# A change to a kernel

A Trainium2 kernel in Tile. Each change is traced through the code before it is run; then its result is given, and at the end why.

## The inputs

From the reference program:

~~~python
D_MODEL = 1024
BATCH = 1
SEQ = 512
DEPTH = 1
CTX_LEN = 256
GRID_W = 64
CHUNK = 64
N_DIR = 2
GLA_HEADS = 4
GLA_DK = 64
GLA_DV = 128
GLA_RANK = 16
GLA_TAU = 16.0
GLA_QK = GLA_HEADS * GLA_DK
GLA_V = GLA_HEADS * GLA_DV
GDN_HEADS = 4
GDN_DK = 128
GDN_DV = 128
GDN_QK = GDN_HEADS * GDN_DK
GDN_V = GDN_HEADS * GDN_DV
CONV_K = 3
CONV_CH = 2 * GDN_QK + GDN_V
EPS = 1e-6
SPLIT_SIZES = (GLA_QK, GLA_QK, GLA_V, GLA_V, N_DIR * GLA_RANK,
               GDN_QK, GDN_QK, GDN_V, GDN_V, N_DIR * GDN_HEADS, N_DIR * GDN_HEADS,
               2 * D_MODEL)
D_IN = sum(SPLIT_SIZES)
DEPTH_2 = 2
HEAD_DIM = 64
NSA_HEADS = 4
NSA_KV_HEADS = 1
CMP_LEN = 32
CMP_STRIDE = 16
CMP_HIDDEN = 128
SEL_BLOCK = 64
SEL_TOP = 16
NSA_WINDOW = 512
MLA_HEADS = 4
MLA_Q_RANK = 256
MLA_KV_RANK = 128
MLA_NOPE = 64
MLA_ROPE = 32
MLA_V = 64
ROPE_THETA = 10000.0
SWA_HEADS = 8
SWA_KV_HEADS = 1
SWA_WINDOW = 128
REL_BUCKETS = 32
REL_MAX_DIST = 512
N_BIAS_HEADS = NSA_HEADS + SWA_HEADS
NEG = -1e30
def setup_inputs(seed=0):
    out = dict(first_inputs(seed))
    for name, value in second_inputs(seed + 1).items():
        if name != "x":
            out[name + "_2"] = value
    return out
def setup_inputs(seed=0):
    import zlib
    import numpy as np
    out = dict(_drawn_inputs(seed))
    spreads = {}
    factors = {'c_ctx': 2.693,
     'gla_ub': 5.999,
     'gla_onorm': 4.464,
     'gdn_onorm': 4.427,
     'b_gate': 4.251,
     'mla_q_norm_2': 3.016,
     'swa_sinks_2': 6.147}
    for name, (base, spread) in spreads.items():
        noise = np.random.default_rng([zlib.crc32(name.encode()), seed]).standard_normal(out[name].shape)
        drawn = base * np.exp(spread * noise) if base else spread * noise
        out[name] = __import__('jax').numpy.asarray(drawn.astype(out[name].dtype))
    for name, factor in factors.items():
        out[name] = (out[name] * factor).astype(out[name].dtype)
    return out
~~~

## The kernel

This version passes the check below. Parts that the changes do not touch are left out, as marked.

~~~python
import math
from contextlib import ExitStack
from itertools import zip_longest
import numpy as np
import concourse.bass as bass
import concourse.tile as tile
from concourse import mybir
F32 = mybir.dt.float32
F32R = mybir.dt.float32r
I32 = mybir.dt.int32
AF = mybir.ActivationFunctionType
ALU = mybir.AluOpType
AX = mybir.AxisListType
PSUM = bass.MemoryType.PSUM
DRAM = bass.MemoryType.DRAM
P = 128
D = 1024
KT = D // P
T = 512
TC = 256
TA = T + TC
NT = T // P
NTC = TC // P
EPS = 1e-6
NEG = -1e30
X0 = TC
def const_tables():
    c = {}
    s, t = np.arange(P)[:, None], np.arange(64)[None, :]
    m = s % 64
    c["mx_f"] = np.where(t < m, 0.0, -NEG)
    c["mx_b"] = np.where(t > m, 0.0, -NEG)
    c["mn_f"] = np.where(m <= t, 0.0, NEG)
    c["mn_b"] = np.where(m >= t, 0.0, NEG)
    t = np.arange(P)[None, :]
    c["blk2"] = m // 32 == np.arange(2)[None]
    return {k: np.ascontiguousarray(v, np.float32) for k, v in c.items()}
def const_tables_gla():
    c = {}
    s, t = np.arange(P)[:, None], np.arange(P)[None, :]
    c["diag2"] = 2.0 * np.eye(P)
    for m in (64, 32, 16, 8, 4, 2, 1):
        c[f"gl{m}"] = (s // (2 * m) == t // (2 * m)) & (s // m != t // m)
    return {k: np.ascontiguousarray(v, np.float32) for k, v in c.items()}
def const_tables_tri():
    c = {}
    s, t = np.arange(P)[:, None], np.arange(P)[None, :]
    same = s // 64 == t // 64
    c["tri_f"] = same & (s <= t)
    c["tri_b"] = same & (s >= t)
    c["tri_a"] = same
    return {k: np.ascontiguousarray(v, np.float32) for k, v in c.items()}
def t5_bucket(d):
    d = np.maximum(d, 0)
    large = 16 + (np.log(np.maximum(d, 1).astype(np.float32) / np.float32(16))
                  / np.float32(math.log(512 / 16)) * np.float32(16)).astype(np.int32)
    return np.where(d < 16, d, np.minimum(large, 31))
# ... lines 58 to 79 left out
    return {k: np.ascontiguousarray(v, np.float32) for k, v in c.items()}, hot
def packed(tables):
    at, n = {}, 0
    for name, v in tables.items():
        at[name] = (n, v.shape[1])
        n += v.shape[1]
    return at, n
TABLES = (const_tables(), *const_tables_2(), const_tables_gla(), const_tables_tri())
BANKS = {
    "sb": "CC", "mm": "A", "sm": "EBBE", "cm0": "ACCC", "cm1": "CCC", "tr": "D", "f": "B", "b": "C", "o": "DD",
    "g": "EE", "st": "EBCCDE", "s": "B", "ot": "C", "oo": "DE", "nv": "AA", "nk": "DC", "nc": "BDACEE",
    "nq": "B", "ng": "AAACE", "lq": "A", "lk": "A", "gb": "AABBCCDE", "sq": "A", "mp": "BA", "gp": "A",
    "lx": "AE", "ly": "B", "gt": "BD", "fa": "A", "fb": "A", "fc": "A", "mt": "BBDD", "ga": "A", "sn": "BBE",
    "on": "C", "no": "D", "sc": "ED", "oc": "EAE", "sl": "B", "ol": "C", "lo": "AD", "ro": "ABBADEBB"
}
class K:
    def __init__(self, tc, ins, ctx):
        self.tc, self.nc, self.ins, self.ctx = tc, tc.nc, ins, ctx
        self.n = 0
        self.flip = 0
        self.split_on = "PVV"
        self.step = 256
        self.tables = {}
        self.turn = {}
    def pool(self, name, bufs=1, space=None, stack=None, side=None):
        kw = {} if space is None else {"space": space}
        if side:
            kw["side"] = side
        return (stack or self.ctx).enter_context(self.tc.tile_pool(name=name, bufs=bufs, **kw))
    def t(self, pool, shape, dt=F32, tag=None, bufs=None):
        self.n += 1
        kw = {} if bufs is None else {"bufs": bufs}
        return pool.tile(list(shape), dt, tag=tag or f"t{self.n}", name=f"{tag or 't'}_{self.n}", **kw)
    def one(self, stack, shape, dt=F32, side=None):
        self.n += 1
        return self.t(self.pool(f"p{self.n}", stack=stack, side=side), shape, dt)
    def ps(self, name="sm"):
        self.turn[name] = self.turn.get(name, -1) + 1
        tags = BANKS[name]
        tag = tags[self.turn[name] % len(tags)]
        return self.t(self.psum, [P, 512], F32, tag=tag, bufs=1 + (tag in "ABC"))
    def load_tables(self, which, stack=None, side=None, rows=P, t=None):
        at, n = packed(TABLES[which])
        if t is None:
            t = self.t(self.pool(f"tables{which}", stack=stack, side=side), [P, n], F32)
        self.nc.sync.dma_start(t[:rows], self.ins[f"const{which}"][:rows])
        self.tables.update({name: t[:, a:a + m] for name, (a, m) in at.items()})
    def const(self, name):
        return self.tables[name]
def mm(k, out, lhsT, rhs, start=True, stop=True, **kw):
    return k.nc.tensor.matmul(out, lhsT, rhs, start=start, stop=stop, **kw)
def tr(k, out, in_):
    return k.nc.tensor.transpose(out, in_, k.ident[:in_.shape[0], :in_.shape[0]])
def flat(ap):
    names = " ".join(f"d{i}" for i in range(len(ap.shape)))
    return ap.rearrange(f"{names} -> ({names})") if len(ap.shape) > 1 else ap
def bc(ap, shape):
    return ap.to_broadcast(shape)
def split(k, raw, hi, lo):
    k.nc.scalar.copy(hi, raw)
    k.flip += 1
    eng = k.nc.gpsimd if k.split_on[k.flip % len(k.split_on)] == "P" else k.nc.vector
    eng.tensor_tensor(lo, raw, hi.bitcast(F32), op=ALU.subtract)
class Weights:
    def __init__(self, k, src, pieces, kt=KT, width=P, home=None):
        w = src.rearrange("(kt p) n -> p kt n", p=P)
        self.per = max(1, 512 // width)
        self.tiles = []
        gaps, at0 = [], 0
        for at, n in sorted((at, n) for _, n, at in pieces) + [(width, 0)]:
            if at > at0:
                gaps.append((at0, at))
            at0 = at + n
        for k0 in range(0, kt, self.per):
            n = min(self.per, kt - k0)
            raw = k.t(k.wpool, [P, n, width], F32, tag="wraw", bufs=k.w_bufs)
            hi, lo = home[k0 // self.per] if home else [k.t(k.wpool, [P, n, width], F32R, tag=tag, bufs=k.w_bufs)
                                                        for tag in ("whi", "wlo")]
            for g0, g1 in gaps:
                k.nc.gpsimd.memset(raw[:, :, g0:g1], 0.0)
            for col, m, at in pieces:
                k.nc.sync.dma_start(raw[:, :, at:at + m], w[:, k0:k0 + n, col:col + m])
            split(k, raw, hi, lo)
            self.tiles.append((hi, lo))
    def __call__(self, kt, c0, n):
        return [x[:, kt % self.per, c0:c0 + n] for x in self.tiles[kt // self.per]]
def three(k, out, a, b, first, last):
    (ahi, alo), (bhi, blo) = a, b
    mm(k, out, ahi, bhi, start=first, stop=False)
    mm(k, out, ahi, blo, start=False, stop=False)
    mm(k, out, alo, bhi, start=False, stop=last)
def project(k, w, h, n=T, c0=0, tag="mm", step=None):
    ps = k.ps(tag)
    h = [x if isinstance(x, list) else [x[:, kt] for kt in range(x.shape[1])] for x in h]
    m = len(h[0])
    step = step or k.step
    for a in range(0, n, step):
        b = min(a + step, n)
        for kt in range(m):
            three(k, ps[:, a:b], w(kt, c0, P), [x[kt][:, a:b] for x in h], kt == 0, kt == m - 1)
    return ps[:, :n]
def by_tokens(k, w, h, tt, n, ps):
    for kt in range(KT):
        three(k, ps[:, :n], [x[:, kt, tt * P:tt * P + P] for x in h], w(kt, 0, n), kt == 0, kt == KT - 1)
    return ps[:, :n]
def power(k, out, x, scale, eps):
    nc = k.nc
    nc.vector.tensor_scalar(out, x, scale, eps, op0=ALU.mult, op1=ALU.add)
    nc.gpsimd.tensor_tensor(out, out, k.mhalf[:out.shape[0], :out.shape[1]], op=ALU.pow)
def rms_rows(k, pool, x, n, tag):
    nc = k.nc
    junk = k.t(pool, [P, n], F32, tag="junk", bufs=2)
    ss = k.t(pool, [P, 1], F32, tag=tag + "ss", bufs=4)
    nc.scalar.activation(junk, x, AF.Square, accum_out=ss)
    r = k.t(pool, [P, 1], F32, tag=tag + "r", bufs=4)
    power(k, r, ss, 1.0 / n, EPS)
    return r
def setup(k):
    nc = k.nc
    k.cpool = k.pool("consts")
    k.dram = k.pool("dram", space=DRAM)
    k.psum = k.pool("psum", space=PSUM)
    k.wpool = k.pool("w")
    k.w_bufs = 4
    k.ident = k.t(k.cpool, [P, P], F32)
    k.mhalf = k.t(k.cpool, [P, 32], F32)
    nc.vector.memset(k.mhalf, -0.5)
    k.ones = k.t(k.cpool, [P, P], F32)
    nc.vector.memset(k.ones, 1.0)
def load_vectors(k, stack):
    nc, ins, pool = k.nc, k.ins, k.cpool
    first = [("c", "c", 8), ("c_ctx", "c_ctx", 8)]
    rows = [("b_mod", "b_mod", 24), ("norm_g", "norm_g", 8),
            ("b_gate", "b_gate", 16), ("gla_ub", "gla_ub", 4),
            ("q_norm", "mla_q_norm_2", 4), ("kv_norm", "mla_kv_norm_2", 2),
            ("gla_onorm", "gla_onorm", 1), ("gdn_onorm", "gdn_onorm", 1)]
    k.vec = {}
    tmp = k.pool("vec", stack=stack, side="right")
    def columns(names, queue):
        total = sum(n for _, _, n in names)
        st = k.t(tmp, [P, P])
        out = k.t(pool, [P, total])
        a = 0
        for name, src, n in names:
            queue.dma_start(st[a:a + n], flat(ins[src]).rearrange("(b p) -> b p", p=P))
            k.vec[name] = out[:, a:a + n]
            a += n
        ps = k.ps("st")
        tr(k, ps[:, :total], st[:total])
        nc.vector.tensor_copy(out, ps[:, :total])
        return out
    nc.scalar.dma_start(k.ident, ins["ident"])
    k.vec["cc"] = columns(first, nc.scalar)
    yield
    k.conv = columns([("conv", "gdn_conv", 108)], nc.gpsimd).rearrange("p (a b) -> p a b", b=12)
    columns(rows, nc.gpsimd)
    k.bgate2 = k.t(pool, [P, 16])
    nc.vector.tensor_scalar(k.bgate2, k.vec["b_gate"], 0.5, None, op0=ALU.mult)
    yield
def modulate(k, hx, hc, lhs, tab, tri, room):
    nc, ins = k.nc, k.ins
    V, A, G = nc.vector, nc.scalar, nc.gpsimd
    room = [r.rearrange("p a b c -> p (a b c)")[:, i:i + D] for r in room for i in range(0, r[0].size(), D)]
    with ExitStack() as es:
        vectors = load_vectors(k, es)
        next(vectors)
        pre = k.pool("pre", stack=es, side="right")
        xres = k.t(pre, [P, NT, D], F32)
        cres = k.t(pre, [P, NTC, D], F32)
        for dst, src, n in ((cres, ins["ctx"][0], NTC), (xres, ins["x"][0], NT)):
            for a in range(0, n, 2):
                nc.scalar.dma_start(dst[:, a:a + 2], src[a * P:(a + 2) * P].rearrange("(t p) d -> p t d", p=P))
        xT = k.t(pre, [P, KT, T], F32)
        cT = k.t(pre, [P, KT, TC], F32)
        sc = k.t(pre, [P, 16], F32)
        A.activation(sc, k.vec["cc"], AF.Tanh, scale=0.5)
        V.scalar_tensor_tensor(sc, sc, 1.0, k.vec["cc"], op0=ALU.add, op1=ALU.mult)
        wide = k.t(pre, [P, KT, 32], F32)
        G.memset(wide, 0.0)
        V.tensor_scalar(wide[:, :, 0:2], sc.rearrange("p (v kt) -> p kt v", v=2), 0.5, None, op0=ALU.mult)
        G.tensor_copy(lhs, wide[:, :, 0:2])
        next(vectors)
        mod = [(k.ps("mm")) for _ in range(2)]
        for j in range(2):
            for kt in range(0, KT, 2):
                for u in range(2):
                    w = room[(8 * j + kt + u) % len(room)].rearrange("p (a n) -> p a n", a=2)
                    c = u * D + 512 * j
                    nc.sync.dma_start(w, ins["w_mod"][0, kt * P:(kt + 2) * P, c:c + 512].rearrange("(a p) n -> p a n", p=P))
                    for a in range(2):
                        mm(k, mod[j][32 * u:32 * u + 32], wide[:, kt + a], w[:, a], kt + a == 0, kt + a == KT - 1)
        k.load_tables(4, t=tri)
        k.load_tables(0, t=tab)
        for src, n, dst in ((cres, NTC, cT), (xres, NT, xT)):
            for tt in range(n):
                r = rms_rows(k, pre, src[:, tt], D, "x")
                V.tensor_scalar(src[:, tt], src[:, tt], r, None, op0=ALU.mult)
            for kt in range(KT):
                ps = k.ps("st")
                for tt in range(n):
                    tr(k, ps[:, tt * P:(tt + 1) * P], src[:, tt, kt * P:(kt + 1) * P])
                (V.tensor_copy if kt % 2 else A.copy)(dst[:, kt], ps[:, :n * P])
        for j in range(2):
            modsb = k.t(pre, [64, 512], F32)
            V.tensor_copy(modsb, mod[j][:64])
            ps = k.ps("st")
            for b in range(4):
                tr(k, ps[:, b * 64:(b + 1) * 64], modsb[:, b * P:(b + 1) * P])
            half = ps[:, :256].rearrange("p (b u r) -> p u b r", b=4, u=2)
            bmod = k.vec["b_mod"][:, :16].rearrange("p (u b) -> p u b", u=2)[:, :, 4 * j:4 * j + 4]
            cols = k.t(pre, [P, 2, 2, 4], F32)
            for v in range(2):
                V.tensor_tensor(cols[:, v], half[:, :, :, v], bmod, op=ALU.add)
                V.scalar_tensor_tensor(cols[:, v, 1], cols[:, v, 1], 1.0, k.vec["norm_g"][:, 4 * j:4 * j + 4],
                                       op0=ALU.add, op1=ALU.mult)
            for v, src, (hi, lo) in ((1, cT, hc), (0, xT, hx)):
                for b in range(4):
                    kt = 4 * j + b
                    shift, scale = (cols[:, v, u, b:b + 1] for u in range(2))
                    A.activation(hi[:, kt], src[:, kt], AF.Identity, scale=scale, bias=shift)
                    V.tensor_scalar(src[:, kt], src[:, kt], scale, shift, op0=ALU.mult, op1=ALU.add)
                    (G if v or b == 3 else V).tensor_tensor(lo[:, kt], src[:, kt], hi[:, kt].bitcast(F32), op=ALU.subtract)
def silu2(k, out, x, tmp=None):
    tmp = out if tmp is None else tmp
    k.nc.scalar.activation(tmp, x, AF.Tanh, scale=0.5)
    k.nc.vector.scalar_tensor_tensor(out, tmp, 1.0, x, op0=ALU.add, op1=ALU.mult)
def first_block(k, es):
    spill = {n: k.t(k.dram, [m, P, T], F32) for n, m in (("ma", 8), ("bg", 4), ("mb", 8))}
    spill["gt"] = k.t(k.dram, [2, 512], F32)
    win = k.ins["w_in"][0]
    em = ExitStack()
    with ExitStack() as e0:
        rq = k.t(k.cpool, [P, NT, 4], F32)
        op = k.pool("o", stack=e0, side="right")
        with ExitStack() as e1:
            hx = [k.one(e1, [P, KT, T], F32R) for _ in range(2)]
            big = k.pool("fb", stack=e1)
            tab = k.t(big, [P, packed(TABLES[0])[1]])
            s = {"kn": k.t(big, [P, 6, 4, P], F32), "v": k.t(big, [P, 6, 4, P], F32),
                 "kc": k.t(big, [P, 4, TC], F32), "kq": k.t(big, [P, 4, 8, P], F32), "rq": rq}
            oa = k.t(op, [P, NT, 4, P], F32, tag="o", bufs=1)
            with ExitStack() as e2:
                hc = [k.one(e2, [P, KT, TC], F32R) for _ in range(2)]
                tri = k.one(e2, [P, 3 * P])
                lhs = k.t(big, [P, KT, 2], F32)
                modulate(k, hx, hc, lhs, tab, tri, [s[n] for n in ("kn", "v", "kq")])
                with ExitStack() as e3:
                    bias_rows(k, e3)
                cp = k.pool("conv", stack=e2)
                with ExitStack() as e3:
                    k.load_tables(3, e3, side="right")
                    lp = k.pool("gla", stack=e3, side="right")
                    gates = small_block(k, big, lp, win, hx, hc)
                    gla(k, lp, win, hx, hc, gates, oa, 0)
                    convs(k, cp, win, hx, hc, 0, s)
                    gla(k, lp, win, hx, hc, gates, oa, 1)
                convs(k, cp, win, hx, hc, 1, s)
            gp = k.pool("gdnp", stack=e0, side="right")
            gc = k.pool("gdnc", stack=e1, side="right")
            fp = k.pool("fill", stack=e1)
            ya = [k.one(e1, [P, 4, T], F32R) for _ in range(2)]
            k.split_on = "VP"
            gla_out(k, fp, win, hx, oa, ya)
            ob = k.t(op, [P, NT, 4, P], F32, tag="o", bufs=1)
            Ls = [k.t(gp, [P, 4, 6, 64], F32, tag="L", bufs=2) for _ in range(2)]
            AT = [gdn_scores(k, gp, gates, pp, s, Ls) for pp in range(2)]
            TT = [gdn_inverses(k, gp, gc, gates, d, Ls[d]) for d in range(2)]
            gdn_chains(k, gp, gc, gates, s, TT, AT, ob)
            gdn_gates(k, fp, win, hx, spill)
            yb = gdn_gated(k, gp, gc, ob, rq, spill)
            fillers(k, fp, win, hx, lhs, ya, spill)
        k.h = [k.one(es, [P, KT, T], F32R) for _ in range(2)]
        x = k.t(k.pool("x", stack=es), [P, NT, D], F32)
        k.lpool = k.pool("layer", stack=es)
        k.nc.sync.dma_start(x, k.ins["x"][0].rearrange("(t p) d -> p t d", p=P))
        k.split_on = "V"
        finish = merge(k, em, yb, spill, x)
    finish()
    k.split_on = "PV"
    em.close()
    return x
def residual_gate(k, pool, lhs, spill):
    nc = k.nc
    ps = k.ps("mm")
    for kt in range(KT):
        for j in range(2):
            w = k.t(k.wpool, [P, 512], F32, tag="wraw", bufs=k.w_bufs)
            nc.sync.dma_start(w, k.ins["w_mod"][0, kt * P:(kt + 1) * P, 2 * D + 512 * j:2 * D + 512 * j + 512])
            mm(k, ps[32 * j:32 * j + 2], lhs[:, kt], w, kt == 0, kt == KT - 1)
    y, bias = (k.t(pool, [P, T], F32, tag="fill", bufs=2) for _ in range(2))
    for j in range(2):
        nc.sync.dma_start(bias[32 * j:32 * j + 1], k.ins["b_mod"][0:1, 2 * D + 512 * j:2 * D + 512 * j + 512])
        nc.vector.tensor_tensor(y[32 * j:32 * j + 1], ps[32 * j:32 * j + 1], bias[32 * j:32 * j + 1], op=ALU.add)
        nc.sync.dma_start(spill["gt"][j:j + 1], y[32 * j:32 * j + 1])
def gdn_gates(k, pool, win, hx, spill):
    nc = k.nc
    for b in range(4):
        y = k.t(pool, [P, T], F32, tag="fill", bufs=2)
        silu2(k, y, project(k, Weights(k, win, [(3104 + P * b, P, 0)]), hx, T, tag="fa"))
        nc.sync.dma_start(spill["bg"][b], y)
def fillers(k, pool, win, hx, lhs, ya, spill):
    nc = k.nc
    for b in range(16):
        if b == 12:
            residual_gate(k, pool, lhs, spill)
        y = k.t(pool, [P, T], F32, tag="fill", bufs=2)
        ps = project(k, Weights(k, win, [(3632 + P * b, P, 0)]), hx, T, tag="fb")
        nc.scalar.activation(y, ps, AF.Tanh, bias=k.bgate2[:, b:b + 1], scale=0.5)
        if b < 8:
            if b % 2 == 0:
                w = Weights(k, k.ins["w_gla_out"][0], [(P * b, 256, 0)], kt=4, width=256)
            ps = project(k, w, ya, T, b % 2 * P, tag="fc")
            nc.vector.scalar_tensor_tensor(y, y, 1.0, ps, op0=ALU.add, op1=ALU.mult)
            nc.sync.dma_start(spill["ma"][b], y)
        else:
            nc.sync.dma_start(spill["mb"][b - 8], y)
def rows_out(k, mT, src, home, done, after=None):
    w = Weights(k, src, [(0, 512, 0)], width=512)
    ps = [k.ps("ro") for _ in range(NT)]
    for tt in range(NT):
        by_tokens(k, w, mT, tt, 512, ps[tt])
    w = Weights(k, src, [(512, 512, 0)], width=512, home=[[x[:, None] for x in h] for h in home])
    for tt in range(NT):
        done(tt, 0, ps[tt])
    for tt in range(NT + 1):
        if tt < NT:
            ps = k.ps("ro")
            by_tokens(k, w, mT, tt, 512, ps)
        if tt and after:
            after(tt - 1)
        if tt < NT:
            done(tt, 512, ps)
def gdn_gated(k, pool, small, ob, rq, spill):
    nc = k.nc
    V, A, G = nc.vector, nc.scalar, nc.gpsimd
    out = {}
    for half in (1, 0):
        hi = k.t(pool, [P, 1536], F32R, tag="L", bufs=2)[:, :D].rearrange("p (h n) -> p h n", h=4)
        lo = k.t(pool, [P, 4, 256], F32R, tag=("lt", "X")[half], bufs=1)
        ys = k.t(pool, [P, 6, 256], F32, tag=("TT", "row")[half], bufs=2 - half)[:, :4]
        nc.sync.dma_start(ys, spill["bg"][:, :, 256 * half:256 * half + 256].rearrange("h p n -> p h n"))
        for i in (2, 3) if half else (1, 0):
            ss, r2 = (k.t(small, [P, 4], F32, tag=tag, bufs=2) for tag in ("oss", "or2"))
            V.tensor_tensor(r2, rq[:, i], rq[:, i], op=ALU.mult)
            for h in range(4):
                junk = k.t(small, [P, 256], F32, tag="Y", bufs=2)[:, :P]
                A.activation(junk, ob[:, i, h], AF.Square, accum_out=ss[:, h:h + 1])
            V.tensor_tensor(ss, ss, r2, op=ALU.mult)
            power(k, ss, ss, 1.0 / P, EPS)
            V.tensor_tensor(ss, ss, rq[:, i], op=ALU.mult)
            V.tensor_tensor(ob[:, i], ob[:, i], bc(ss[:, :, None], [P, 4, P]), op=ALU.mult)
        for pp in range(2):
            heads = slice(2 * pp, 2 * pp + 2)
            ps = k.ps("mt")
            for n in range(4):
                tr(k, ps[:, n * P:(n + 1) * P], ob[:, 2 * half + n % 2, 2 * pp + n // 2])
            y4, p4 = (x.rearrange("p (n u j) -> p n u j", u=2, j=64)
                      for x in (ys[:, heads].rearrange("p h n -> p (h n)"), ps))
            for u in range(2):
                V.scalar_tensor_tensor(y4[:, :, u], p4[:, :, 1 - u], k.vec["gdn_onorm"][:, 0:1], y4[:, :, u],
                                       op0=ALU.mult, op1=ALU.mult)
            split(k, ys[:, heads], hi[:, heads], lo[:, heads])
        out[half] = hi, lo
    return out
def merge(k, es, yb, spill, x):
    nc, ins = k.nc, k.ins
    V, A, G = nc.vector, nc.scalar, nc.gpsimd
    mT = k.h
    gt, fg = (k.one(es, [P, D]) for _ in range(2))
    pool = k.pool("merge", stack=es)
    nc.scalar.dma_start(gt, flat(spill["gt"]).partition_broadcast(P))
    nc.scalar.dma_start(fg, ins["final_g"].partition_broadcast(P))
    norm_pre = vector_row(k, "norm_pre_2", 0)
    for half in (1, 0):
        ns = slice(256 * half, 256 * half + 256)
        for b in range(0, KT, 2):
            w = Weights(k, ins["w_gdn_out"][0], [(P * b, 256, 0)], kt=4, width=256)
            g, m = (k.t(pool, [P, 2, 256], F32, tag=tag, bufs=4) for tag in "gm")
            nc.sync.dma_start(g, spill["mb"][b:b + 2, :, ns].rearrange("b p n -> p b n"))
            nc.sync.dma_start(m, spill["ma"][b:b + 2, :, ns].rearrange("b p n -> p b n"))
            ps = k.ps("mp").rearrange("p (b n) -> p b n", b=2)
            for u in range(2):
                for kt in range(4):
                    three(k, ps[:, u], w(kt, u * P, P), [y[:, kt] for y in yb[half]], kt == 0, kt == 3)
            V.scalar_tensor_tensor(g, g, 1.0, ps, op0=ALU.add, op1=ALU.mult)
            G.tensor_tensor(m, m, g, op=ALU.add)
            split(k, m, mT[0][:, b:b + 2, ns], mT[1][:, b:b + 2, ns])
    def finish():
        wr = k.pool("wr", stack=es, side="right")
        home = [[k.t(wr, [P, T], F32R) for _ in range(2)] for _ in range(KT)]
        sq = k.t(pool, [P, NT, 2], F32)
        def done(tt, c, ps):
            t = k.t(pool, [P, T], F32, tag="g", bufs=4)
            V.scalar_tensor_tensor(t, ps, 0.25, gt[:, c:c + T], op0=ALU.mult, op1=ALU.mult)
            xs = x[:, tt, c:c + T]
            (V if c else G).tensor_tensor(xs, xs, t, op=ALU.add)
            A.activation(t, xs, AF.Square, accum_out=sq[:, tt, c // T:c // T + 1])
            if c:
                r = k.t(pool, [P, 1], F32, tag="mr", bufs=4)
                V.tensor_reduce(r, sq[:, tt], op=ALU.add, axis=AX.X)
                power(k, r, r, 1.0 / D, EPS)
                V.scalar_tensor_tensor(x[:, tt], x[:, tt], r, fg, op0=ALU.mult, op1=ALU.mult)
        rows_out(k, mT, ins["w_o"][0], home, done, lambda tt: to_features(k, x, norm_pre, k.h, tt))
    return finish
def gla_out(k, pool, win, hx, oa, ya):
    nc = k.nc
    V, A, G = nc.vector, nc.scalar, nc.gpsimd
# ... lines 487 to 493 left out
    for h in range(4):
        y = k.t(pool, [P, T], F32, tag="fill", bufs=2)
        silu2(k, y, project(k, Weights(k, win, [(1024 + P * h, P, 0)]), hx, T, tag="gp"))
        ps = k.ps("gt")
        for i in range(NT):
            tr(k, ps[:, i * P:(i + 1) * P], oa[:, i, h])
        V.scalar_tensor_tensor(y, ps, k.vec["gla_onorm"][:, 0:1], y, op0=ALU.mult, op1=ALU.mult)
        split(k, y, ya[0][:, h], ya[1][:, h])
def softplus_tail(k, u, e):
    nc = k.nc
    for a, b in zip(u, e):
        nc.vector.scalar_tensor_tensor(b, a, -1.0, a, op0=ALU.mult, op1=ALU.max)
    for b in e:
        nc.scalar.activation(b, b, AF.Exp, scale=-1.0)
    for b in e:
        nc.scalar.activation(b, b, AF.Ln, bias=1.0)
def small_block(k, pool, lpool, win, hx, hc):
    nc, ins = k.nc, k.ins
    V, A, G = nc.vector, nc.scalar, nc.gpsimd
# ... lines 513 to 528 left out
    ps = k.ps()
    pv = ps[:, :6 * 48].rearrange("p (t c) -> p t c", c=48)
    for t in range(6):
        tr(k, pv[:, t], sm[:, t * P:(t + 1) * P])
    beta = k.t(pool, [P, 6, 8], F32)
    A.activation(beta, pv[:, :, 32:40], AF.Tanh, scale=0.5)
    V.tensor_scalar(beta, beta, 0.5, 0.5, op0=ALU.mult, op1=ALU.add)
# ... lines 536 to 540 left out
    V.scalar_tensor_tensor(u, u, 0.0, e, op0=ALU.max, op1=ALU.add)
# ... lines 542 to 544 left out
    ps = k.ps()
# ... lines 546 to 558 left out
    V.tensor_tensor(ekl, tot, gam, op=ALU.subtract)
    V.tensor_scalar(ekl, ekl, 0.0, None, op0=ALU.min)
# ... lines 561 to 575 left out
    for a, n in ((0, 4), (4, 2)):
        ps = k.ps()
        for t in range(n):
            tr(k, ps[:8, t * P:(t + 1) * P], gam[:, a + t])
        V.tensor_copy(gT[:, a * P:(a + n) * P], ps[:8, :n * P])
    g["rows"] = k.t(k.dram, [2, 8, 6, 64], F32)
# ... lines 582 to 584 left out
def gla(k, pool, win, hx, hc, g, oa, b):
    nc, ins = k.nc, k.ins
    V, A, G = nc.vector, nc.scalar, nc.gpsimd
# ... lines 588 to 597 left out
    for d in range(2):
        V.scalar_tensor_tensor(gg[d], gg[d], 0.0, cum[d], op0=ALU.min, op1=ALU.subtract)
        for t in range(6):
            ts = slice(t * P, (t + 1) * P)
            V.tensor_tensor_scan(cum[d][:, ts], k.ones, gg[d][:, ts], 0.0, op0=ALU.mult, op1=ALU.add)
        V.tensor_copy(tot[d], cum[d].rearrange("p (t i) -> p t i", i=P)[:, :, P - 1])
# ... lines 604 to 619 left out
    for d in range(2):
# ... lines 621 to 629 left out
        tiles = (0, 1, 2, 3, 4) if d == 0 else (1, 0, 5, 4, 3)
        for a, ts in ((0, (0, 1)), (1, sorted(tiles[2:]))):
            ps = k.ps()
            for j, t in enumerate(ts):
                tr(k, ps[:, j * P:(j + 1) * P], e[:, t * P:(t + 1) * P])
            A.copy(ht[:, ts[0]:ts[0] + len(ts)].rearrange("p t i -> p (t i)"), ps[:, :len(ts) * P])
        kh.append((ht, tiles))
# ... lines 637 to 642 left out
    for d in range(2):
        ht, tiles = kh[d]
        part = slice(64 * d, 64 * d + 64)
        order = (0, 1, 2, 3) if d == 0 else (3, 2, 1, 0)
        prev = None
        for j, t in enumerate(tiles):
            ps = k.ps()
            out = s0 if j == 0 else st[:, order[j - 1]]
            for h in range(2):
                mm(k, ps[part, h * P:(h + 1) * P], ht[:, t, 64 * h:64 * h + 64], v[:, t, h])
            if prev is None:
                A.copy(out[part].rearrange("p h e -> p (h e)"), ps[part, :2 * P])
            else:
                for h in range(2):
                    V.scalar_tensor_tensor(out[part, h], prev[part, h], ebl[part, h, t:t + 1],
                                           ps[part, h * P:(h + 1) * P], op0=ALU.mult, op1=ALU.add)
            prev = out
    qe = k.t(pool, [P, 2, T], F32, tag="aqe", bufs=1)
    for d in range(2):
# ... lines 662 to 668 left out
        for h in range(2):
            hs = slice(64 * h, 64 * h + 64)
            V.tensor_tensor(qe[64 * d:64 * d + 64, h], qT[hs], e[hs], op=ALU.mult)
    att = k.t(pool, [P, NT, 2, P], F32, tag="att", bufs=1)
    for m in (0, 64, 32, 16, 8, 4, 2, 1):
# ... lines 674 to 697 left out
        for h in range(2):
            ps = k.ps()
            hs = slice(64 * h, 64 * h + 64)
            for i in range(NT):
                mm(k, ps[:, i * P:(i + 1) * P], km[hs, i * P:(i + 1) * P], qm[hs, i * P:(i + 1) * P])
# ... lines 703 to 708 left out
        ps = k.ps()
# ... lines 710 to 714 left out
def conv_block(k, pool, win, hx, hc, blk, y, out, bank):
    nc = k.nc
    V, A, G = nc.vector, nc.scalar, nc.gpsimd
# ... lines 718 to 737 left out
    ps = project(k, w, hx, T, tag=bank).rearrange("p (r c) -> p r c", c=64)
    A.copy(pad[:, 1:9, 1:65], ps)
    def tap(j):
        return pad[:, j // 3:j // 3 + 8, j % 3:j % 3 + 64], k.conv[:, j, blk:blk + 1]
    acc = y[:, -T:].rearrange("p (r c) -> p r c", c=64)
    part = k.t(pool, [P, T], F32, tag="th", bufs=1).rearrange("p (r c) -> p r c", c=64)
    A.activation(acc, ps, AF.Copy, scale=tap(4)[1])
    for n, j in enumerate((0, 1, 2)):
        src, c = tap(j)
        if n == 0:
            G.tensor_scalar(part, src, c, 0.0, op0=ALU.mult, op1=ALU.add)
        else:
            one = k.t(pool, [P, T], F32, tag="tap", bufs=1).rearrange("p (r c) -> p r c", c=64)
            if n == 1:
                A.activation(one, src, AF.Copy, scale=c)
            else:
                G.tensor_scalar(one, src, c, 0.0, op0=ALU.mult, op1=ALU.add)
            G.tensor_tensor(part, part, one, op=ALU.add)
    for j in (3, 5, 6, 7, 8):
        src, c = tap(j)
        V.scalar_tensor_tensor(acc, src, c, acc, op0=ALU.mult, op1=ALU.add)
    V.tensor_tensor(acc, acc, part, op=ALU.add)
    a, b = y[:, -T:], k.t(pool, [P, T], F32, tag="th", bufs=1)
    if out is not None:
        a, b = (z.rearrange("p (t i) -> p t i", i=P) for z in (a, b))
    silu2(k, a if out is None else out, a, b)
def by_tile(ap):
    return ap.rearrange("p (t a) (b j) -> p t (a b) j", a=2, b=2)
def convs(k, pool, win, hx, hc, pp, s):
    nc = k.nc
    V, A, G = nc.vector, nc.scalar, nc.gpsimd
    kn, v, kc, kq, rq = (s[n] for n in ("kn", "v", "kc", "kq", "rq"))
    for hd in (2 * pp, 2 * pp + 1):
# ... lines 771 to 773 left out
        for a, n in ((0, 2), (2, 4)):
            ps = k.ps("tr")
            for t in range(n):
                tr(k, ps[:, t * P:(t + 1) * P], y[:, (a + t) * P:(a + t + 1) * P])
            for t in range(n):
                junk = k.t(pool, [P, NT, P], F32, tag="sq", bufs=1)[:, 0]
                A.activation(junk, ps[:, t * P:(t + 1) * P], AF.Square, accum_out=rk[:, a + t:a + t + 1])
            power(k, rk[:, a:a + n], rk[:, a:a + n], 1.0, 4 * EPS)
            V.tensor_tensor(kn[:, a:a + n, hd], ps[:, :n * P].rearrange("p (t d) -> p t d", d=P),
                            bc(rk[:, a:a + n, None], [P, n, P]), op=ALU.mult)
            ps = k.ps("tr")
            for t in range(n):
                tr(k, ps[:, t * P:(t + 1) * P], kn[:, a + t, hd])
            if a:
                A.copy(by_tile(kq[:, hd])[:, :, 0:4:3],
# ... lines 789 to 791 left out
    for hd in (2 * pp, 2 * pp + 1):
        y = k.t(pool, [P, TA], F32, tag="y", bufs=2)
        conv_block(k, pool, win, hx, hc, 8 + hd, y, None, f"cm{pp}")
        for a, n in ((0, 2), (2, 4)):
            ps = k.ps("tr")
            for t in range(n):
                tr(k, ps[:, t * P:(t + 1) * P], y[:, (a + t) * P:(a + t + 1) * P])
            A.activation(v[:, a:a + n, hd], ps[:, :n * P].rearrange("p (t d) -> p t d", d=P), AF.Copy, scale=0.5)
    for hd in (2 * pp, 2 * pp + 1):
        y = k.t(pool, [P, TA], F32, tag="y", bufs=2)
        q = by_tile(kq[:, hd])[:, :, 1:3].rearrange("p t u j -> p t (u j)")
        conv_block(k, pool, win, hx, None, hd, y[:, :T], q, f"cm{pp}")
        ps = k.ps("tr")
        sq = k.t(pool, [P, NT, P], F32, tag="sq", bufs=1)
        A.activation(sq, q, AF.Square)
# ... lines 807 to 813 left out
def gdn_scores(k, pool, g, pp, s, Ls):
    nc = k.nc
    V, A, G = nc.vector, nc.scalar, nc.gpsimd
    kc, kq = s["kc"], s["kq"]
    def part(u):
        return slice(64 * u, 64 * u + 64)
    hv = "p (h t j) -> p h t j"
    rows = k.t(pool, [P, 2, 2, 6, 64], F32, tag="row", bufs=1)
    for d in range(2):
        for u in range(2):
            nc.sync.dma_start(rows[part(u), d].rearrange("p h t j -> p (h t j)"),
                              flat(g["rows"][u, 4 * d + 2 * pp:4 * d + 2 * pp + 2]).partition_broadcast(64))
    KK = k.t(pool, [P, 2, 6, 64], F32, tag="KK", bufs=1)
    KQ = k.t(pool, [P, 2, 4, 64], F32, tag="KQ", bufs=1)
    tag = "g" if pp == 0 else "tr"
    ps = k.ps(tag)
    pv = ps[:, :256].rearrange(hv, h=2, t=2)
    for h in range(2):
        for c in range(4):
            kk = kc[:, 2 * pp + h, 64 * c:64 * c + 64]
            mm(k, pv[part(c % 2), h, c // 2], kk, kk)
    A.copy(KK[:, :, :2], pv)
    for tp in range(2):
        ps = k.ps(tag)
        pv = ps.rearrange(hv, h=2, t=2)
        for h in range(2):
            for t in range(2):
                for u in range(2):
                    c = kq[:, 2 * pp + h, 4 * tp + 2 * t + u]
                    mm(k, pv[part(u), h, t], c[:, 64 * u:64 * u + 64], c)
        for u in range(2):
            A.copy(KK[part(u), :, 2 + 2 * tp:4 + 2 * tp], pv[part(u), :, :, 64 * u:64 * u + 64])
            V.tensor_copy(KQ[part(u), :, 2 * tp:2 * tp + 2], pv[part(u), :, :, 64 - 64 * u:128 - 64 * u])
    AT = k.t(pool, [P, 2, 2, 4, 64], F32, tag="AT", bufs=2)
    def each(name, d):
        return bc(g[name][:, :, 4 * d + 2 * pp:4 * d + 2 * pp + 2].rearrange("p t h -> p h t")[:, :, :, None],
                  [P, 2, 6, 64])
    for d in range(2):
        row = rows[:, d]
        V.tensor_tensor(row, row, each("gam", d), op=ALU.subtract)
        L = Ls[d][:, 2 * pp:2 * pp + 2]
# ... lines 855 to 858 left out
        V.tensor_tensor(L, L, KK, op=ALU.mult)
# ... lines 860 to 863 left out
def gdn_inverses(k, pool, late, g, d, L):
    nc = k.nc
    V, A, G = nc.vector, nc.scalar, nc.gpsimd
    tags = ("g", "f") if d == 0 else ("tr", "g")
    at = [0]
    def ps_():
        at[0] += 1
        return k.ps(tags[at[0] % len(tags)])
    quarters = [slice(32 * q, 32 * q + 32) for q in range(4)]
    diag = k.t(late, [P, 32, 32], F32, tag="diag", bufs=1)
    G.memset(diag[:, 24:], 0.0)
    for q, ps in enumerate(quarters):
# ... lines 876 to 878 left out
    X = k.t(pool, [P, 32, 32], F32, tag="X", bufs=1)
# ... lines 880 to 897 left out
    TT = k.t(pool, [P, 4, 6, 64], F32, tag="TT", bufs=2)
# ... lines 899 to 903 left out
    for pp in range(2):
        yps, d2 = (ps_()[:, :384].rearrange("p (n j) -> p n j", j=32) for _ in range(2))
        Y = k.t(late, [P, 12, 32], F32, tag="Yt", bufs=2)
# ... lines 907 to 909 left out
        for ps in rows_j:
            A.mul(Y[ps], yps[ps], -1.0)
        for n in range(12):
            for u in range(2):
                mm(k, d2[rows_j[u], n], cmp[0][rows_j[u], 12 * pp + n], Y[rows_j[u], n])
        heads = slice(2 * pp, 2 * pp + 2)
        for ps in rows_j:
            V.tensor_tensor(TT[ps, heads, :, 32 * ib:32 * ib + 32], d2[ps].rearrange("p (h t) j -> p h t j", h=2),
                            bc(beta[ps, heads, :, None], [32, 2, 6, 32]), op=ALU.mult)
    return TT
def gdn_chains(k, early, pool, g, s, TTs, ATs, ob):
    nc = k.nc
    V, A, G = nc.vector, nc.scalar, nc.gpsimd
# ... lines 923 to 929 left out
    def two(ps):
        return ps[:, :2 * P].rearrange("p (h e) -> p h e", h=2)
    def chunk(pp, step, d, name):
        TT, AT = TTs[d], ATs[pp]
        heads = slice(2 * pp, 2 * pp + 2)
        c = order[name][step]
        tl, u = c // 2, c % 2
        xi = tl - 2
        part = slice(64 * u, 64 * u + 64)
        qpart = slice(64 - 64 * u, 128 - 64 * u)
        hh = slice(4 * d + 2 * pp, 4 * d + 2 * pp + 2)
        r, vn = (k.t(pool, [P, 2, P], F32, tag=f"{tag}{pp}{name}", bufs=1) for tag in "rv")
        Sn = turn[pp, name][step % 2]
        if step > 0:
            S = state[pp, name]
# ... lines 945 to 947 left out
            for h in range(2):
                if xi < 0:
                    mm(k, ps[part, h], kc[:, 2 * pp + h, c * 64:c * 64 + 64], S[:, h])
                else:
                    mm(k, ps[:, h], kq[:, 2 * pp + h, c - 4], S[:, h])
                yield
            for h in range(2):
                e = 4 * d + 2 * pp + h
                V.scalar_tensor_tensor(r[part, h], ps[part, h], g["neg"][part, tl, e:e + 1],
                                       v[part, tl, 2 * pp + h], op0=ALU.mult, op1=ALU.add)
            yield
            if xi >= 0:
# ... lines 960 to 971 left out
        ps = two(k.ps(name))
        for h in range(2):
            if step == 0:
                mm(k, ps[part, h], TT[part, 2 * pp + h, tl], v[part, tl, 2 * pp + h])
            else:
                mm(k, ps[part, h], TT[part, 2 * pp + h, tl], r[part, h])
            yield
        if step < 11:
            V.tensor_tensor(r[part], ps[part], bc(g["ekl"][part, tl, hh, None], [64, 2, P]), op=ALU.mult)
        if xi >= 0:
            A.copy(vn[part], ps[part])
        yield
        if step < 11:
            ps = two(k.ps(name))
            for h in range(2):
                mm(k, ps[:, h], kn[part, tl, 2 * pp + h], r[part, h])
            if step == 0:
                V.tensor_copy(Sn, ps)
# ... lines 990 to 993 left out
        if xi >= 0:
            ps = two(k.ps("o"))
            for h in range(2):
                mm(k, ps[qpart, h], AT[part, d, h, xi], vn[part, h])
                yield
            V.tensor_tensor(dst, dst, ps[qpart], op=ALU.add)
# ... lines 1000 to 1003 left out
def second_block(k, x, out):
    k.step = 512
    with ExitStack() as es:
        k.load_tables(1, es)
        bias, sbias = load_bias(k, k.pool("bias", stack=es))
        pool = k.pool("b2", stack=es)
        k.cmp = [k.t(pool, [P, P], F32) for _ in range(NT)]
        for t in k.cmp:
            k.nc.gpsimd.memset(t, 0.0)
        for l in range(2):
            layer(k, pool, l, x, bias, sbias, out if l == 1 else None)
def bias_rows(k, es):
# ... lines 1016 to 1022 left out
    ps = k.ps()
    tr(k, ps[:32, :12], rb)
    nc.vector.tensor_copy(lhs[:32], ps[:32, :12])
    k.bias_dram = []
    for name, h0, nh, width in (("hot", 0, 4, T), ("hots", 4, 8, 256)):
        n = width + P
        row = k.t(tp, [8, T + P], F32)
# ... lines 1030 to 1040 left out
def load_bias(k, pool):
    out = []
    for many, nh, width in k.bias_dram:
        t = k.t(pool, [P, nh, width], F32)
        k.nc.sync.dma_start(t, bass.AP(tensor=many.tensor, offset=many.offset + P - 1,
                                       ap=[[width + P - 1, P], [P * (width + P), nh], [1, width]]))
        out.append(t)
    return out
def vector_row(k, name, l):
    g = k.t(k.lpool, [P, D], F32, tag=name, bufs=1)
    k.nc.scalar.dma_start(g, k.ins[name][l].partition_broadcast(P))
    return g
def to_features(k, x, g, dst, tt):
# ... lines 1054 to 1059 left out
    for a in (0, 4):
        ps = k.ps("ot")
        for j in range(4):
            tr(k, ps[:, j * P:(j + 1) * P], xn[:, (a + j) * P:(a + j + 1) * P])
        ps = ps.rearrange("p (j t) -> p j t", t=P)
        hi, lo = (d[:, a:a + 4, tt * P:(tt + 1) * P] for d in dst)
        nc.scalar.copy(hi, ps)
        nc.vector.tensor_tensor(lo, ps, hi.bitcast(F32), op=ALU.subtract)
def layer(k, pool, l, x, bias, sbias, out):
    nc, ins = k.nc, k.ins
    V, A, G = nc.vector, nc.scalar, nc.gpsimd
# ... lines 1071 to 1077 left out
    norm_pre = None if out is not None else vector_row(k, "norm_pre_2", l + 1)
    for b in range(KT):
        split(k, mix[b], h[0][:, b], h[1][:, b])
    home = [[], []]
    for n, tag, at in ((4, "aq", 0), (2, "kd", 0), (2, "kl", 0), (3, "cT", 1), (2, "cq", 1), (2, "wq", 1), (1, "wkv", 1)):
# ... lines 1083 to 1087 left out
    def done(tt, c, ps):
        V.tensor_tensor(u[tt][:, c:c + T], ps, norm_post[:, c:c + T], op=ALU.mult)
        junk = k.t(pool, [P, T], F32, tag="X", bufs=7)
        A.activation(junk, ps, AF.Square, accum_out=sq[:, tt, c // T:c // T + 1])
        if c:
            ss = k.t(pool, [P, 1], F32, tag="ss", bufs=4)
            V.tensor_reduce(ss, sq[:, tt], op=ALU.add, axis=AX.X)
            power(k, ss, ss, 1.0 / D, 4 * EPS)
            V.scalar_tensor_tensor(x[:, tt], u[tt], ss, x[:, tt], op0=ALU.mult, op1=ALU.add)
            if out is not None:
                nc.sync.dma_start(out[tt * P:(tt + 1) * P], x[:, tt])
    rows_out(k, h, ins["w_out_2"][l], home, done,
             None if out is not None else lambda tt: to_features(k, x, norm_pre, h, tt))
def rotated(k, pool, ps):
    V = k.nc.vector
    rope = k.const("rope")
    a, b = (k.t(pool, [P, T], F32, tag="w2k", bufs=2)[:96] for _ in range(2))
    V.tensor_tensor(a[64:], ps[64:96], rope[64:96], op=ALU.mult)
    V.tensor_tensor(b[64:], ps[96:], rope[96:], op=ALU.mult)
    V.tensor_tensor(a[64:], a[64:], b[64:], op=ALU.add)
    return a
def compress(k, pool, l, kv):
    nc, ins = k.nc, k.ins
    V, A, G = nc.vector, nc.scalar, nc.gpsimd
    pos = k.t(pool, [32, P], F32, tag="hid", bufs=2)
    nc.scalar.dma_start(pos, flat(ins["cmp_pos_2"][l]).rearrange("(r p) -> r p", p=P))
    ps = k.ps("oc")
    tr(k, ps[:, :32], pos)
    pT = k.t(pool, [P, 2, 16], F32, tag="posT", bufs=1)
    V.tensor_copy(pT.rearrange("p w i -> p (w i)"), ps[:, :32])
# ... lines 1118 to 1138 left out
    for w in range(2):
        y = k.t(pool, [32, P], F32, tag="hid", bufs=2)[:31]
        silu2(k, y, hid[64 * w:64 * w + 31, :P])
        ps = k.ps("oc")
        tr(k, ps[:, :31], y)
        t = k.t(pool, [P, 31], F32, tag="hidT", bufs=2)
        V.tensor_scalar(t, ps[:, :31], 0.5, None, op0=ALU.mult)
        hT.append(t)
    kc = k.t(pool, [P, 31], F32, tag="kc", bufs=1)
    ps = k.ps("sc")
# ... lines 1149 to 1152 left out
    ps = k.ps("sc")
# ... lines 1154 to 1157 left out
def gate_block(k, win, h, blk, mix):
    w = Weights(k, win, [(1708 + P * blk, P, 0)])
    silu2(k, mix[blk], project(k, w, h, tag="gb"))
def gated(k, blk, o, mix):
    k.nc.vector.tensor_tensor(mix[blk], mix[blk], o, op=ALU.mult)
def stacked(k, dst, ps, u, scale):
    a, b = (slice(64 * v, 64 * v + 64) for v in (u, 1 - u))
    k.nc.scalar.activation(dst[a], ps[a], AF.Copy, scale=scale)
    k.nc.vector.scalar_tensor_tensor(dst[b], ps[a], scale, dst[a].bitcast(F32), op0=ALU.mult, op1=ALU.subtract)
def doubled(k, hi, lo, ps, u):
    a, b = (slice(64 * v, 64 * v + 64) for v in (u, 1 - u))
    for c in (a, b):
        k.nc.scalar.copy(hi[c], ps[a])
    for c in (a, b):
        k.nc.vector.tensor_tensor(lo[c], ps[a], hi[a].bitcast(F32), op=ALU.subtract)
def scores(k, pool, pairs, mask, scale, first, acc, tag="s"):
    n = pairs[0][1].shape[1]
    ps = k.ps(tag)
    for j, (qT, kT) in enumerate(pairs):
        mm(k, ps[:, :n], qT, kT, j == 0, j == len(pairs) - 1)
    X = k.t(pool, [P, T], F32, tag="X", bufs=7)
    k.nc.vector.tensor_tensor_reduce(X[:, :n], ps[:, :n], mask, scale=-scale, scalar=first, op0=ALU.add,
                                     op1=ALU.min, accum_out=acc)
    return X[:, :n]
def soft(k, X, acc, total):
    k.nc.scalar.activation(X, X, AF.Exp, bias=acc, scale=-1.0, accum_out=total)
def turned(k, pool, X, norm, tag="ot"):
    k.nc.vector.tensor_scalar(X, X, norm, None, op0=ALU.mult)
    n = X.shape[1] // P
    ps = k.ps(tag)
    for j in range(n):
        tr(k, ps[:, j * P:(j + 1) * P], X[:, j * P:(j + 1) * P])
    pt = k.t(pool, [P, T], F32, tag="pt", bufs=4)
    k.nc.scalar.copy(pt[:, :n * P], ps[:, :n * P])
    return [pt[:, j * P:(j + 1) * P] for j in range(n)]
def products(k, o, qs, terms):
    for j in range(len(terms[0])):
        for u in range(2):
            v, p = terms[u][j]
            mm(k, o[64 * u:64 * u + 64, qs], v, p, j == 0, j == len(terms[u]) - 1)
def nsa(k, pool, l, win, h, bias, mix):
    nc, ins = k.nc, k.ins
    V, A, G = nc.vector, nc.scalar, nc.gpsimd
# ... lines 1201 to 1205 left out
    ps = project(k, Weights(k, win, [(384, 64, 0), (512, 64, 64)]), h, tag="nk")
# ... lines 1207 to 1212 left out
        ps = project(k, Weights(k, win, [(P * b, P, 0)]), h, tag="nq")
# ... lines 1214 to 1217 left out
    ps = k.ps("ot")
    pv = ps[:, :NT * 76].rearrange("p (t c) -> p t c", c=76)
    for tt in range(NT):
        tr(k, pv[:, tt], cg[:76, tt * P:(tt + 1) * P])
    k.cv = k.t(pool, [P, NT, 64], F32, tag="cv", bufs=1)
    V.tensor_copy(k.cv, pv[:, :, :64])
    gate = k.t(pool, [P, NT, 12], F32, tag="gate", bufs=1)
    A.activation(gate, pv[:, :, 64:], AF.Tanh, scale=0.5)
    V.tensor_scalar(gate, gate, 0.5, 0.5, op0=ALU.mult, op1=ALU.add)
    for b in range(2):
        gate_block(k, win, h, b, mix)
        o = k.ps("no")
        for i in range(NT):
            qs = slice(i * P, (i + 1) * P)
            n = min(31, 7 + 8 * i)
            c0 = 415 - P * i
            ks = slice(0, (i + 1) * P)
            Xs, norms = [], []
            for u in range(2):
# ... lines 1237 to 1241 left out
                X = k.cmp[i][:, 64 * u:64 * u + 64]
# ... lines 1243 to 1257 left out
            ps = k.ps("on")
            tr(k, ps[:, :P], k.cmp[i])
            pc = k.t(pool, [P, P], F32, tag="pc", bufs=2)
            A.copy(pc, ps[:, :P])
# ... lines 1262 to 1268 left out
def latent(k, pool, l, win, h, mix):
    nc, ins = k.nc, k.ins
    V, A, G = nc.vector, nc.scalar, nc.gpsimd
# ... lines 1272 to 1285 left out
    for u in range(3):
        ps = k.ps("ot")
        for tt in range(NT):
            tr(k, ps[:, tt * P:(tt + 1) * P], ckv[:, tt] if u == 2 else cq[:, tt, u * P:(u + 1) * P])
        g = k.vec["kv_norm"][:, l:l + 1] if u == 2 else k.vec["q_norm"][:, 2 * l + u:2 * l + u + 1]
        A.activation(cT[:, u], ps, AF.Copy, scale=g)
# ... lines 1292 to 1299 left out
    ps = project(k, Weights(k, win, [(1580, 64, 0), (1036, 32, 64), (1052, 16, 96), (1036, 16, 112)]), h, tag="lk")
# ... lines 1301 to 1304 left out
    for b in range(2):
# ... lines 1306 to 1321 left out
        ps = k.ps("ly")
# ... lines 1323 to 1326 left out
        for i in range(NT):
            qs = slice(i * P, (i + 1) * P)
            terms = []
            for u in range(2):
                mx = k.t(pool, [P, 1], F32, tag="mx", bufs=6)
                sm = k.t(pool, [P, 1], F32, tag="sum", bufs=6)
                X = scores(k, pool, [(qf[:, u, qs], kf[:, u, :(i + 1) * P])],
# ... lines 1334 to 1339 left out
def sliding(k, pool, l, win, h, sbias, mix):
    nc, ins = k.nc, k.ins
    V, A, G = nc.vector, nc.scalar, nc.gpsimd
# ... lines 1343 to 1345 left out
    for g in range(2):
        qs = [k.t(pool, [P, 2, T], F32R, tag=tag, bufs=1) for tag in ("sq", "kf")]
        for w in range(2):
# ... lines 1349 to 1351 left out
            gate_block(k, win, h, 4 + 2 * g + w, mix)
        heads = slice(4 * g, 4 * g + 4)
        for i in range(NT):
            if i % 2 == 0:
# ... lines 1356 to 1360 left out
            for w in range(2):
                for u in range(2):
                    n = 2 * w + u
                    ks = slice(j0 * P, (i + 1) * P)
                    t = slice(i * P, (i + 1) * P)
                    X = scores(k, pool, [(qs[w][:, u, t], k.ck[0][:, ks]), (qs[w][:, u, t], k.ck[1][:, ks])],
                               sbias[:, 4 * g + n, (P if i == 0 else 0):], 1.0, sink[:, 1, 4 * g + n:4 * g + n + 1],
# ... lines 1368 to 1375 left out
            for u in range(2):
                ps = k.ps("ot")
                for w in range(2):
                    X, n = Xs[2 * w + u], 2 * w + u
                    V.tensor_scalar(X, X, sm[:, n:n + 1], None, op0=ALU.mult)
                    for j in range(nj):
                        tr(k, ps[:, (nj * w + j) * P:(nj * w + j + 1) * P], X[:, j * P:(j + 1) * P])
                p = k.t(pool, [P, T], F32, tag="pt", bufs=4)
                m = 2 * nj * P
# ... lines 1385 to 1393 left out
_NAMES = ['x', 'c', 'ctx', 'c_ctx', 'w_mod', 'b_mod', 'norm_g', 'w_in', 'gla_up', 'gla_ub', 'gla_onorm',
# ... lines 1395 to 1397 left out
def extra_inputs():
    c = {f"const{i}": np.concatenate(list(t.values()), axis=1) for i, t in enumerate(TABLES)}
    return {"ident": np.eye(P, dtype=np.float32), **c}
def body(tc, ins, out):
    with ExitStack() as es:
        k = K(tc, ins, es)
        setup(k)
        x = first_block(k, es)
        second_block(k, x, out)
def kernel(**inputs):
# ... lines 1408 to 1412 left out
    ins = {n: nc.dram_tensor(n, a.shape, mybir.dt.from_np(a.dtype), kind="ExternalInput").ap()
           for n, a in arrays.items()}
    out = nc.dram_tensor("out", (1, T, D), F32, kind="ExternalOutput").ap()
# ... lines 1416 to 1420 left out
~~~

## The check

Each version is built for the chip and then run in the instruction-level simulator with its race detector on. The run must end, and the outputs must be finite and agree with the reference within bounds. A version can fail by a data race, a semaphore race, a deadlock, NaN or inf, wrong values, a read of memory that it has not written, or a refusal by the build. The simulator fills memory that was never written with NaN and refuses most reads of bytes that still belong to an earlier tile. Tile gives a tile its slot at its first write; tiles of one tag take their slots in the order in which the code first writes them, while other ready work may be reordered; a deadlock over slots is found when the kernel is built.

## Change 1, to the kernel above

~~~diff
--- before.py
+++ after.py
@@ -267,7 +267,9 @@
                     c = u * D + 512 * j
                     nc.sync.dma_start(w, ins["w_mod"][0, kt * P:(kt + 2) * P, c:c + 512].rearrange("(a p) n -> p a n", p=P))
                     for a in range(2):
-                        mm(k, mod[j][32 * u:32 * u + 32], wide[:, kt + a], w[:, a], kt + a == 0, kt + a == KT - 1)
+                        q = 64 * a + 32 * u
+                        mm(k, mod[j][q:q + 32], wide[:, kt + a], w[:, a], kt == 0, kt == KT - 2,
+                           tile_position=(0, q))
         k.load_tables(4, t=tri)
         k.load_tables(0, t=tab)
         for src, n, dst in ((cres, NTC, cT), (xres, NT, xT)):
@@ -280,11 +282,14 @@
                     tr(k, ps[:, tt * P:(tt + 1) * P], src[:, tt, kt * P:(kt + 1) * P])
                 (V.tensor_copy if kt % 2 else A.copy)(dst[:, kt], ps[:, :n * P])
         for j in range(2):
-            modsb = k.t(pre, [64, 512], F32)
-            V.tensor_copy(modsb, mod[j][:64])
+            modsb = k.t(pre, [P, 512], F32)
+            V.tensor_copy(modsb, mod[j])
             ps = k.ps("st")
             for b in range(4):
-                tr(k, ps[:, b * 64:(b + 1) * 64], modsb[:, b * P:(b + 1) * P])
+                for a in range(2):
+                    part = slice(64 * a, 64 * a + 64)
+                    mm(k, ps[:, b * 64:(b + 1) * 64], modsb[part, b * P:(b + 1) * P], k.ident[part, part],
+                       a == 0, a == 1)
             half = ps[:, :256].rearrange("p (b u r) -> p u b r", b=4, u=2)
             bmod = k.vec["b_mod"][:, :16].rearrange("p (u b) -> p u b", u=2)[:, :, 4 * j:4 * j + 4]
             cols = k.t(pre, [P, 2, 2, 4], F32)
~~~

### Trace

1. The diff, hunk by hunk.
- Hunk 1 (`modulate`, weight loop): the output moves from `mod[j][32*u:32*u+32]` to `mod[j][q:q+32]` with `q = 64*a + 32*u`. The flags become `kt == 0` and `kt == KT - 2`, and `tile_position=(0, q)` is added. It touches the two PSUM tiles `mod[0]`, `mod[1]` (tag "A", bufs 2), now on all 128 partitions.
- Hunk 2a: `modsb` in pool `pre` grows from [64, 512] to [128, 512], and the copy reads all of `mod[j]`.
- Hunk 2b: each of four transposes becomes two matmuls into `ps[:, b*64:(b+1)*64]` (name "st"). The operands are `modsb[part, ...]` and `k.ident[part, part]`, with `part` = 0:64 and then 64:128, start at `a == 0`, stop at `a == 1`.

2. Hunk 1, loop by hand for one j. `kt` takes 0, 2, 4, 6.
- kt=0: u=0 gives q=0 (a=0) and q=64 (a=1); u=1 gives q=32 and q=96. All four have start=True.
- kt=2 and kt=4: the same four q, start=False, stop=False.
- kt=6 (= KT-2): the same four q, stop=True.
Quadrant q receives `wide[:, kt+a]` for kt+a in {0,2,4,6} when a=0 and {1,3,5,7} when a=1. Each of the eight k-tiles is counted once per u, across the two halves.

3. Does one group's start clear another's written-bits? Four groups are open at once in one bank. The Trainium skill page "PSUM — Partial Sum Buffer" says a starting matmul clears bits over the bank only on the 32-partition quadrants it writes, and that groups in different quadrants are independent. Here `wide[:, kt+a]` is [128, 32], so M=32 and each output is exactly one quadrant at 0, 32, 64 or 96. Each quadrant gets one start, on its own first matmul. Closed.

4. Is the tile position legal, and can these writes collide? The Trainium skill page "TensorE: Matmul & The Clock Gate" requires the row position to match the operands' start partition and the column position to match the output's, at 0/32/64/96. `wide` and `w` start at partition 0 with K=128; the output starts at q. So (0, q) matches. All four writes use the same row tile and differ by column tile, on disjoint quadrants of the bank, so none share bank × quadrant.

5. Who writes what `V.tensor_copy(modsb, mod[j])` reads? Partitions 0:32, 32:64, 64:96 and 96:128 are each written over all 512 columns, since `w[:, a]` is [128, 512]. `G.memset(wide, 0.0)` precedes the write of columns 0:2, so rows 2..31 of each quadrant come out as zeros, not unwritten bytes. The read is from one PSUM input into fp32 SBUF, which is legal on VectorE.

6. Space. `modsb` is 512 × 4 = 2048 bytes per partition before and after, as an allocation reserves its bytes on all 128 partitions. The number of `k.ps` calls is unchanged, so the "st" rotation "EBCCDE" and the slots of tag "A" are as before. No deadlock over slots arises from this.

7. Hunk 2b, values. A matmul gives `lhsT.T @ rhs`. For b=0, a=0: lhsT = `modsb[0:64, 0:128]` (K=64, M=128), rhs = `ident[0:64, 0:64]`, output [128, 64] with out[p, r] = modsb[r, p]. For a=1: lhsT = `modsb[64:128, 0:128]`, rhs = `ident[64:128, 64:128]`, also a 64×64 identity, adding modsb[64+r, p]. Column r = 32u + row then holds the even half plus the odd half. This is the layout that `half = ps[:, :256].rearrange("p (b u r) -> p u b r", b=4, u=2)` expects. `k.ident` is loaded whole by `nc.scalar.dma_start(k.ident, ins["ident"])` in `load_vectors`, before this read.

8. Hunk 2b, written-bits. Issue order is (b0,a0 start), (b0,a1 stop), (b1,a0 start), and so on to (b3,a1 stop). The start at b=1 clears bits over the whole bank but leaves data, and group b=0 has no further matmul. Each group closes before the next opens, provided program order holds. In exact order the sums would be right, in columns 0:64, 64:128, 128:192, 192:256.

9. Hunk 2b, row tiles. Which part of the array does each matmul use? For a=0 both operands start at partition 0 with K=64: row tile (0, 0). For a=1 both start at partition 64 with K=64: row tile (64, 0). Both write `ps[:, b*64:(b+1)*64]`, all 128 partitions, so they share the bank, all four quadrants and even the same bytes. N is 64 fp32 columns.

10. Does anything order these two writes? They are neighbours on TensorE, with no other instruction between them. Matmuls start and end in program order, but matmuls in distinct row groups run concurrently, starting a few nanoseconds apart. The Trainium skill page "PSUM — Partial Sum Buffer" states that different row tiles may not access one bank at the same time, that software must synchronise them, and that two such writes of one tiling mode into one bank × quadrant raise the collision error at four or more fp32 columns per matmul. Tile gives two TensorE instructions queue order only, which does not separate row tiles; it inserts no semaphore between them. The code adds none either: there is no wait, and both matmuls write one tile `ps`. All inputs are ready together, because a single `tensor_copy` fills both halves of `modsb`, so no wait on data spaces them. The suspicion does not close: this is a bank conflict.

11. How often does it occur? For j=0 the eight matmuls alternate row tiles 0, 64, 0, 64, … into one bank. Every adjacent pair differs in row tile: (b0,a0)/(b0,a1) on the same columns, (b0,a1)/(b1,a0) on disjoint columns of the same bank × quadrant. That is seven unordered pairs for j=0 and seven again for j=1. The replaced transposes all read `modsb` from partition 0, one row tile, so the conflict is new with this hunk.

12. Remaining places. The readers of `half` on VectorE are ordered after the matmuls by Tile as a cross-engine dependency. Both matmul operands are fp32 in SBUF and start at the same partition, and the output is fp32 PSUM within one bank. Whether the builder itself rejects an accumulation group that spans two row tiles, or the column position 96, is not decided by the printed lines; position 96 is among the allowed values.

13. Weighing. Hunk 1 closes on flags, quadrants, tile position and coverage. The arithmetic of hunk 2 is right under strict order. The one fault found is the pair of TensorE writes from row tiles 0 and 64 into one PSUM bank with nothing but queue order between them, present on every schedule and first met at j=0, b=0. Wrong sums would only follow from it. The forecast is a failure as a data race, a PSUM bank conflict.

Verdict before the run: it fails with a data race (chance of passing: 22 in 100).

### Result

The version failed with a data race.

~~~text
PsumBankConflict: PSUM bank conflict (core 0): PE WRITE(B_79_334) and the earlier PE WRITE(B_79_334) both use PSUM bank 2, partitions 0-31, and nothing orders them: the earlier instruction is PE instruction #64 and engine PE is only synchronized with PE instructions through #46. PSUM collision: two Tensor Engine matmuls from different row tiles (stationary operands at SBUF partitions 0 and 64, tiling mode 64x128) write the same PSUM bank quadrant (partitions 0-127 and 0-127) without ordering. The PE array runs different row tiles of one tiling mode concurrently; on trn2 this is NRT error 1004 (PSUM_COLLISION) at 4 or more fp32 columns per matmul and silently wrong sums at 1-2 columns.
Prior Instruction I-335 :  PE Matmult out=[dt.float32@B_79_334_set:[[512, 128], [1, 64]]] in=[dt.float32@t_1_66_set:[[128, 64], [1, 64]], dt.float32@t_78_332_set:[[512, 64], [1, 128]]] start_tensor_calc=True stop_tensor_calc=False tile_size=(64, 128) tile_position=(0, 0) 
Current Instruction I-336 :  PE Matmult out=[dt.float32@B_79_334_set:[[512, 128], [1, 64]]] in=[dt.float32@t_1_66_set+8256:[[128, 64], [1, 64]], dt.float32@t_78_332_set+32768:[[512, 64], [1, 128]]] start_tensor_calc=False stop_tensor_calc=True tile_size=(64, 128) tile_position=(64, 0) 
~~~

## Trying a fix

Steps 9 to 11 already found this. I-335 and I-336 are b=0, a=0 and a=1: `tile_position` (0, 0) and (64, 0), both into `B_79_334`, bank 2. With K=128 and `k.ident[:, part]`, both use one row tile and still select and add the halves.

~~~diff
--- before.py
+++ after.py
@@ -289,5 +289,5 @@
                 for a in range(2):
                     part = slice(64 * a, 64 * a + 64)
-                    mm(k, ps[:, b * 64:(b + 1) * 64], modsb[part, b * P:(b + 1) * P], k.ident[part, part],
+                    mm(k, ps[:, b * 64:(b + 1) * 64], modsb[:, b * P:(b + 1) * P], k.ident[:, part],
                        a == 0, a == 1)
             half = ps[:, :256].rearrange("p (b u r) -> p u b r", b=4, u=2)
~~~

Both operands start at partition 0 with K=128, so queue order suffices for all sixteen matmuls. Column r receives row r at a=0 and row 64+r at a=1; all other products are zero, and `modsb` is fully written. Slots and space are unchanged. Each group closes before the next start. The remaining risk is a later fault that this one hid, such as in the column-tiled writes. Chance of passing: 91 in 100.

The patched version passed the check.

The run confirms that the two sums pass once every matmul in the fold starts at partition 0; the patched version was not run on a chip. The patch cures the fault and keeps both hunks' purpose. It gives up the split contraction: each matmul of the fold now contracts 128 rows in place of 64, and the 64 added rows meet only zeros of `k.ident[:, part]`. The weight loop passed together with this fold.

## Why change 1 failed

The deciding rule is in the message and in the PSUM page that step 10 cites: different row tiles of one tiling mode may not write one bank × quadrant at the same time, and software must order them. Queue order does not do so; between writes of one row tile it suffices. Before the change, each transpose took its rows from partition 0, so consecutive writes to the bank shared a row tile. A chip would be harmed: 64 columns are above the threshold of 4, which gives error 1004 (not run on a chip).

The trace in hindsight. The forecast of a data race was right, by the right cause. Steps 9 and 10 decided it. The first conflict reported is the start and stop pair on columns 0:64, which fits j=0, b=0 as step 13 forecast. The doubt in step 12 is settled: the build accepted both the group spanning two row tiles and column position 96. The patched version keeps the weight-loop change, which supports steps 2 to 5 in the simulator only. No step rested on left-out lines, and no second fault showed.

To carry over. When a change makes matmul operands start at different partitions, as a split contraction does, compare the row tile of each matmul with those of the earlier matmuls that no wait orders before it: if they are different row tiles of one tiling mode and the outputs share a PSUM bank × quadrant, program order does not separate them.
